# A change to a kernel

A Trainium2 kernel in Tile. Each change is traced through the code before it is run; then its result is given, and at the end why.

## The inputs

From the reference program:

~~~python
D_MODEL = 1024
BATCH = 1
SEQ = 1024
DEPTH = 1
HEAD_DIM = 64
CONV_CH = 256
CONV_WIDTH = 31
N_Q_HEADS = 12
N_KV_HEADS = 4
Q_PER_KV = N_Q_HEADS // N_KV_HEADS
NSA_WIDTH = N_Q_HEADS * HEAD_DIM
MIX_WIDTH = CONV_CH + NSA_WIDTH
KV_WIDTH = N_KV_HEADS * HEAD_DIM
CMP_LEN = 32
CMP_STRIDE = 16
CMP_HIDDEN = 256
SEL_BLOCK = 64
SEL_TOPK = 8
WINDOW = 512
Q_BLOCK = 64
N_BRANCH = 3
FORCED_BONUS = 1000.0
D_FF = -(-8 * D_MODEL // (3 * 256)) * 256
IN_COLS = 2 * CONV_CH + NSA_WIDTH + 6 * KV_WIDTH + N_BRANCH * N_Q_HEADS
EPS = 1e-6
kernel_name = "hymba_conformer_nsa_alibi_trunk"
_drawn_inputs = setup_inputs
def setup_inputs(seed: int = 0) -> dict:
    key = jax.random.key(seed)
    ks = jax.random.split(key, 20)
    f32 = jnp.float32
    def nrm(k, shape, scale):
        return jax.random.normal(k, shape, f32) * scale
    return {
        "x": nrm(ks[0], (BATCH, SEQ, D_MODEL), 1.0),
        "attn_norm": 1.0 + nrm(ks[1], (DEPTH, D_MODEL), 0.05),
        "w_in": nrm(ks[2], (DEPTH, D_MODEL, IN_COLS), D_MODEL ** -0.5),
        "conv_w": nrm(ks[3], (DEPTH, CONV_WIDTH, CONV_CH), CONV_WIDTH ** -0.5),
        "conv_b": nrm(ks[4], (DEPTH, CONV_CH), 0.01),
        "conv_ln_g": 1.0 + nrm(ks[5], (DEPTH, CONV_CH), 0.05),
        "conv_ln_b": nrm(ks[6], (DEPTH, CONV_CH), 0.01),
        "cmp_k_pe": nrm(ks[7], (DEPTH, CMP_LEN, HEAD_DIM), 0.1),
        "cmp_k_w1": nrm(ks[8], (DEPTH, CMP_LEN, HEAD_DIM, CMP_HIDDEN), (CMP_LEN * HEAD_DIM) ** -0.5),
        "cmp_k_w2": nrm(ks[9], (DEPTH, CMP_HIDDEN, HEAD_DIM), CMP_HIDDEN ** -0.5),
        "cmp_v_pe": nrm(ks[10], (DEPTH, CMP_LEN, HEAD_DIM), 0.1),
        "cmp_v_w1": nrm(ks[11], (DEPTH, CMP_LEN, HEAD_DIM, CMP_HIDDEN), (CMP_LEN * HEAD_DIM) ** -0.5),
        "cmp_v_w2": nrm(ks[12], (DEPTH, CMP_HIDDEN, HEAD_DIM), CMP_HIDDEN ** -0.5),
        "w_out": nrm(ks[13], (DEPTH, MIX_WIDTH, D_MODEL), MIX_WIDTH ** -0.5),
        "ffn_norm": 1.0 + nrm(ks[14], (DEPTH, D_MODEL), 0.05),
        "w_gate_up": nrm(ks[15], (DEPTH, D_MODEL, 2 * D_FF), D_MODEL ** -0.5),
        "w_down": nrm(ks[16], (DEPTH, D_FF, D_MODEL), D_FF ** -0.5),
        "final_norm": 1.0 + nrm(ks[17], (D_MODEL,), 0.05),
    }
def setup_inputs(seed=0):
    import zlib
    import numpy as np
    out = dict(_drawn_inputs(seed))
    spreads = {}
    factors = {'conv_b': 8.0,
     'conv_ln_g': 2.922,
     'conv_ln_b': 21.595,
     'cmp_k_pe': 38.743,
     'cmp_v_pe': 2.899}
    for name, (base, spread) in spreads.items():
        noise = np.random.default_rng([zlib.crc32(name.encode()), seed]).standard_normal(out[name].shape)
        drawn = base * np.exp(spread * noise) if base else spread * noise
        out[name] = jnp.asarray(drawn.astype(out[name].dtype))
    for name, factor in factors.items():
        out[name] = (out[name] * factor).astype(out[name].dtype)
    return out
~~~

## The kernel

This version passes the check below. Parts that the changes do not touch are left out, as marked.

~~~python
import itertools
import math
from contextlib import ExitStack, contextmanager
import numpy as np
import concourse.bass as bass
import concourse.tile as tile
from concourse import mybir
from concourse.masks import make_identity
from concourse._compat import with_exitstack
F32 = mybir.dt.float32
F32R = mybir.dt.float32r
AF = mybir.ActivationFunctionType
ALU = mybir.AluOpType
AX = mybir.AxisListType
PSUM = bass.MemoryType.PSUM
P = 128
T = 1024
DM = 1024
NT = T // P
KT = DM // P
CONV = 256
WIDTH = 31
HEADS = 12
GROUPS = 4
REP = HEADS // GROUPS
HD = 64
DFF = 2816
NF = DFF // P
# ... lines 29 to 43 left out
WCH = 1096
# ... lines 45 to 67 left out
ACCS = "zs"
# ... lines 69 to 76 left out
def tile_hymba(ctx: ExitStack, tc, x, attn_norm, w_in, conv_w, conv_b, conv_ln_g, conv_ln_b,
# ... lines 78 to 80 left out
    dve, act, pool, pe, sp = nc.vector, nc.scalar, nc.gpsimd, nc.tensor, nc.sync
# ... lines 82 to 84 left out
    cp = ctx.enter_context(tc.tile_pool(name="const", bufs=1, side="left"))
    wp = ctx.enter_context(tc.tile_pool(name="weights", bufs=3, side="left"))
    ps = ctx.enter_context(tc.tile_pool(name="psum", bufs=4, space=PSUM))
    BANKS = {"s": 2, "t": 3, "o": 1, "z": 2}
    ALL = "".join(c for k in range(3) for c in "stoz" if k < BANKS[c] and c != "z") + "zz"
    def bank(name, tag="z"):
        return ps.tile([P, 512], F32, tag=tag, name=name, bufs=BANKS[tag])
    q_d = tc.dram_tile([2, HEADS * HD, T], F32, name="q_d")
# ... lines 93 to 96 left out
    mix_d = tc.dram_tile([2, DM, T], F32, name="mix_d")
# ... lines 98 to 111 left out
    kc = cp.tile([P, GROUPS, 2, 64], F32R, name="kc")
    vcs = cp.tile([P, GROUPS, 2, HD], F32R, name="vcs")
    base = cp.tile([P, T + 384], F32, name="base")
    MM = 0.216
    def run(gen):
        for _ in gen:
            pass
# ... lines 119 to 122 left out
    class Drive:
        def __init__(self):
            self.t, self.sides = 0.0, []
        def side(self, gen, at=0.0):
# ... lines 127 to 134 left out
        def run(self, main):
            for d in main:
                self.t += d
                for s in list(self.sides):
                    if s[0] <= self.t:
                        self.step(s)
# ... lines 141 to 160 left out
    class Feed:
# ... lines 162 to 166 left out
        def get(self, held=0):
            self.n += 1
            self.ahead(self.n - held + self.depth - 1)
            return self.out[self.n - 1]
    turn = [0, ACCS]
# ... lines 172 to 175 left out
    def load_w(parts, a, b, eng=pool):
        raw = wp.tile([P, WCH], F32, tag="raw", name="w_raw", bufs=2)
        hi = wp.tile([P, WCH], F32R, tag="whi", name="w_hi")
        lo = wp.tile([P, WCH], F32R, tag="wlo", name="w_lo")
# ... lines 180 to 184 left out
        for c, src in parts:
# ... lines 186 to 197 left out
    def norm_rows(dst, src, grow, p, tmp, aside=False):
        ss = p.tile([P, 1], F32, tag="ss", name="ss", bufs=4)
        act.activation(tmp, src, AF.Square, accum_out=ss)
# ... lines 201 to 209 left out
    def transpose_tile(src, hhi, hlo, col, tag="t"):
# ... lines 211 to 217 left out
    py_stack, py = open_pool("conv", "left")
# ... lines 219 to 224 left out
    def t3(shape, dt, name, bufs=3):
# ... lines 226 to 238 left out
    def value_tile(ws, g0, dst, t, behind=False):
# ... lines 240 to 261 left out
    def values(feed, g0, dst, hf):
        ws = [feed.get(), feed.get(1)]
# ... lines 264 to 267 left out
    def x_load(t):
        if t in (4, 5):
            xts.append(p2.tile([P, DM], F32, tag="xt", name="xt", bufs=2))
# ... lines 271 to 287 left out
    turn[1] = ACCS3
    g1 = pa.tile([1, DM], F32, name="g1")
    sp.dma_start(g1, attn_norm)
    one = pa.tile([1, P], F32, name="one")
# ... lines 292 to 306 left out
    first = Feed([lambda c=c: win_chunk(c) for ct in range(2) for c in (CONV + ct * P, ct * P)])
# ... lines 308 to 319 left out
    rows = a4("rows")[:, :P]
# ... lines 321 to 324 left out
    turn[1] = ACCS
# ... lines 326 to 385 left out
    def gemm_t(o, wh, wl, hf):
        n = 0
        for k in range(KT):
            for a, b in ((wh, hhi), (wl, hhi), (wh, hlo)):
                mm(o, a[:, k, :], b[hf][k // 4][:, k % 4, :], start=n == 0, stop=n == 3 * KT - 1)
                n += 1
                yield MM
    def project_d(feed, dst, row, halves, scaled=False):
        wh, wl = feed.get()
        for hf in halves:
            o = acc_bank("zo")
            yield from gemm_t(o, wh, wl, hf)
            zh = p1.tile([P, 512], F32R, tag="zh", name="zh", bufs=2)
            zl = p1.tile([P, 512], F32R, tag="zl", name="zl", bufs=2)
            if scaled:
                sc = qsc[:, row // P:row // P + 1]
                act.mul(zh, o, sc)
                lastlo[0] = dve.scalar_tensor_tensor(zl, o, sc, zh.bitcast(F32), op0=ALU.mult, op1=ALU.subtract)
            else:
                split(zh, zl, o)
            for i, z in ((0, zh), (1, zl)):
                sp.dma_start(dst[i, row:row + P, hf * 512:(hf + 1) * 512], z.bitcast(F32))
    def compress_in(feed, pe_col, out):
        ws = [feed.get(), feed.get(1)]
        xh = pa.tile([P, 8, GROUPS, 68], F32R, tag="xc", name="xh", bufs=2)
        xl = pa.tile([P, 8, GROUPS, 68], F32R, tag="xc", name="xl", bufs=2)
# ... lines 412 to 415 left out
        for hf in range(2):
            for m in range(2):
                wh, wl = ws[m]
                o = acc_bank("zc")
                yield from gemm_t(o, wh, wl, hf)
                for g2 in range(2):
                    for l2 in range(2):
                        src = o[g2 * 64:(g2 + 1) * 64, :].rearrange("p (c j l) -> p j c l", j=8, l=2)[:, :, :, l2]
                        sl = slice(l2 * 64, (l2 + 1) * 64)
                        dh = xh[sl, :, m * 2 + g2, hf * 32:hf * 32 + 32]
                        dl = xl[sl, :, m * 2 + g2, hf * 32:hf * 32 + 32]
                        split(dh, dl, src)
        out.extend((xh, xl))
    def silu(u, th):
        act.activation(th, u, AF.Tanh)
        dve.scalar_tensor_tensor(u, th, 1.0, u, op0=ALU.add, op1=ALU.mult)
    def compress(xh, xl, feed, w2, tag, out):
        hs = [bank("h0", tag), bank("h1", tag)]
        n = 0
        for jc in range(4):
            wh, wl = feed.get()
            if jc == 1:
                w2r = pa.tile([P, 2, HD], F32, tag="w2r", name="w2r")
# ... lines 439 to 449 left out
        for ht in range(2):
            bc = pa.tile([P, 1], F32, tag="bc", name="bc", bufs=2)
            dve.tensor_scalar(bc, hs[ht][:, 64:65], 0.5, None, op0=ALU.mult)
            af, th = [pa.tile([P, 256], F32, tag="af", name="af", bufs=2) for _ in range(2)]
            dve.tensor_scalar(af.rearrange("p (g n) -> p g n", g=GROUPS),
                              hs[ht][:, :264].rearrange("p (g n) -> p g n", g=GROUPS)[:, :, 0:64],
                              0.5, bc, op0=ALU.mult, op1=ALU.add)
            silu(af, th)
            split(ah[:, ht, :], al[:, ht, :], af)
        sp.dma_start(w2r, w2[0].rearrange("(t p) d -> p t d", p=P))
        w2h = pa.tile([P, 2, P], F32R, tag="w2h", name="w2h")
        w2l = pa.tile([P, 2, P], F32R, tag="w2l", name="w2l")
        for c in range(2):
            split(w2h[:, :, c * HD:(c + 1) * HD], w2l[:, :, c * HD:(c + 1) * HD], w2r)
        out.extend((ah, al, w2h, w2l))
    def compress_k(ah, al, w2h, w2l):
        o = bank("kc", "o")
# ... lines 467 to 471 left out
        split(kc[:, :, 0, :], kc[:, :, 1, :], o[:, :256].rearrange("p (g n) -> p g n", g=GROUPS))
    def compress_v(ah, al, w2h, w2l):
        o = bank("vc", "o")
        dup = pa.tile([P, 2, 2, GROUPS, 2, 64], F32R, tag="xc", name="dup", bufs=2)
        dh, dl = dup[:, 0], dup[:, 1]
        for c in range(2):
            for d, a in ((dh, ah), (dl, al)):
                dve.tensor_copy(d[:, :, :, c, :], a.bitcast(F32).rearrange("p t (g n) -> p t g n", g=GROUPS))
        for g in range(GROUPS):
            n = 0
            for ht in range(2):
                for a, b in ((dh, w2h), (dh, w2l), (dl, w2h)):
                    pe.matmul(o[:, g * HD:(g + 1) * HD], a[:, ht, g, :, :], b[:, ht, 0:HD],
                              start=n == 0, stop=n == 5)
                    n += 1
        o3 = o[:, :256].rearrange("p (g d) -> p g d", g=GROUPS)
# ... lines 488 to 490 left out
    def conv_loads():
        return [lambda c=c: win_chunk(c) for ct in range(2) for c in (CONV + ct * P, ct * P)]
    def conv_in(feed, hf, wide=False):
        y = py.tile([P, 2, 30 + 512], F32, tag="y", name="y")
        pool.tensor_copy(y[:, :, 0:30], tail)
        for ct in range(2):
            os = []
            for s in range(2):
                os.append(acc_bank("cv"))
                wh, wl = feed.get()
                yield from gemm_t(os[s], wh, wl, hf)
            sg = p1.tile([P, 512], F32, tag="zh", name="sg", bufs=2)
            act.activation(sg, os[0], AF.Tanh, scale=0.5)
            dve.scalar_tensor_tensor(y[:, ct, 30:], sg, 1.0, os[1], op0=ALU.add, op1=ALU.mult)
# ... lines 505 to 508 left out
    def conv_taps(hf):
        y = ys[hf]
        accs = [py.tile([P, 512], F32, tag="cacc", name="cacc", bufs=2) for _ in range(2)]
        for ct in range(2):
            ac = accs[ct]
            dve.tensor_scalar(ac, y[:, ct, 0:512], cols[:, ct:ct + 1], cols[:, 62 + ct:63 + ct], op0=ALU.mult,
                              op1=ALU.add)
            yield 0.0
            for w0 in range(1, WIDTH, 2):
# ... lines 518 to 522 left out
                for w in range(w0, w0 + 2):
                    c = 2 * (w - w0)
                    dve.scalar_tensor_tensor(ac, y[:, ct, w:w + 512], c2[:, c:c + 1], ac, op0=ALU.mult, op1=ALU.add)
                yield 0.0
        for _ in range(3):
# ... lines 528 to 530 left out
    def conv_tail(hf):
        accs = conv_accs[hf]
        for q4 in range(4):
# ... lines 534 to 545 left out
            dve.tensor_scalar(cn, b[:, :256], mv[:, 0:1], rs, op0=ALU.subtract, op1=ALU.mult)
            for _ in range(2):
# ... lines 548 to 552 left out
            cf, th = [py.tile([P, 2, P], F32, tag="cn", name="cf", bufs=2) for _ in range(2)]
            for ct in range(2):
                dve.tensor_scalar(cf[:, ct, :], b[:, ct * P:(ct + 1) * P], cols[:, 64 + ct:65 + ct],
                                  cols[:, 66 + ct:67 + ct], op0=ALU.mult, op1=ALU.add)
# ... lines 557 to 559 left out
            for i in range(2):
                sp.dma_start(mix_d[i, 0:256, t * P:(t + 1) * P].rearrange("(c p) t -> p c t", p=P), m2[i].bitcast(F32))
# ... lines 562 to 564 left out
    def cmp_stage(g, qt):
        i0 = qt * 2
        qc = t3([P, REP, 256], F32R, "qc", 1)
        for w in range(2):
            sp.dma_start(qc[w * 64:(w + 1) * 64].bitcast(F32),
                         q_d[w, g * 192:(g + 1) * 192, i0 * P:(i0 + 2) * P].rearrange("(r d) t -> d r t", d=HD))
        s = t3([P, 6, 64], F32, "cs", 2)
        s4 = s.rearrange("p (i r) n -> p i r n", r=REP)
        yield 0.0
        for il in range(2):
            sb = bank("sc", "s")
            for r in range(REP):
                pe.matmul(sb[:, r * P:(r + 1) * P], qc[:, r, il * P:(il + 1) * P], kc[:, g], start=True, stop=True)
            sb4 = sb[:, :384].rearrange("p (r c n) -> p r c n", r=REP, c=2)
            dve.tensor_tensor(s4[:, il], sb4[:, :, 0, :], cb[:, i0 + il, :].unsqueeze(1).to_broadcast([P, REP, 64]),
# ... lines 580 to 586 left out
        dve.tensor_tensor(bm.rearrange("p (i r) -> p i r", r=REP), m.rearrange("p (i r) -> p i r", r=REP),
                          slo[:, g * REP:(g + 1) * REP].unsqueeze(1).to_broadcast([P, 2, REP]), op=ALU.mult)
        l = p1.tile([P, 6], F32, tag="cl", name="cl", bufs=3)
        for u in range(6):
            act.activation(s[:, u, :], s[:, u, :], AF.Exp, scale=-SLOPES[g * REP + u % REP], bias=bm[:, u:u + 1],
# ... lines 592 to 594 left out
        pool.tensor_tensor(s, s, l.unsqueeze(2).to_broadcast([P, 6, 64]), op=ALU.mult)
        pg = t3([P, 6, 64], F32, "pg", 2)
        gt = gates[:, i0:i0 + 2, g * 9:(g + 1) * 9].rearrange("p i (r b) -> p i r b", b=3)[:, :, :, 0]
        pool.tensor_tensor(pg.rearrange("p (i r) n -> p i r n", r=REP), s4,
                           gt.unsqueeze(3).to_broadcast([P, 2, REP, 64]), op=ALU.mult)
# ... lines 600 to 606 left out
        for e in range(2):
            src = pt3[e * 64:(e + 1) * 64]
            act.copy(pct[0:64, :, e, :], src)
            dve.tensor_sub(pct[64:128, :, e, :], src, pct[0:64, :, e, :].bitcast(F32))
        sp.dma_start(pc_d[g, qt], pct.bitcast(F32).rearrange("p v e q -> p (v e q)"))
# ... lines 612 to 628 left out
        chosen[g].append(us)
        if qt == 3:
# ... lines 631 to 636 left out
            dve.tensor_scalar(bt, ut[0:16, :], BIG, None, op0=ALU.mult)
            sp.dma_start(bias_d[g], bt)
            done.add(("bias", g))
    chosen = [[] for _ in range(GROUPS)]
    def attention(p, bufs, extra, ratio):
        parts = ((0, 1, 2, 3), (4, 5, 6, 7))
        steps = [(part, g, i, br) for part in range(2) for g in range(GROUPS) for i in parts[part] for br in (1, 0)]
        kt, vt, q2s, pcts, prs, accs, both = {}, {}, {}, {}, {}, {}, {}
# ... lines 645 to 647 left out
        def load_pair(g, i):
            q2 = p.tile([P, REP, 2 * P], F32R, tag="q", name="q2", bufs=bufs["q"])
            for w in range(2):
                sp.dma_start(q2[w * 64:(w + 1) * 64].bitcast(F32),
                             q_d[w, g * 192:(g + 1) * 192, i * P:(i + 2) * P].rearrange("(r d) t -> d r t", d=HD))
            for j in range(2):
                q2s[g, i + j] = [[q2[:, r, j * P:(j + 1) * P]] * 2 for r in range(REP)]
        def load(st):
# ... lines 656 to 658 left out
            if i == parts[part][0]:
                assert not hf or (("kv", g // 2) in done and ("v", g // 2) in done)
                src = (ks_d, kw_d)[br]
                kk = p.tile([P, 2, T], F32R, tag=f"k{br}", name="kt", bufs=bufs["k"])[:, :, :ns * P]
                kf = kk.bitcast(F32)
                sl = src[:, g * 64:(g + 1) * 64, :ns * P].rearrange("w d t -> d w t")
                sp.dma_start(kf[0:64], sl)
                if br == 1 or not hf:
                    sp.dma_start(kf[64:128], sl)
                else:
                    sp.dma_start(kf[64:128, 0, :], sl[:, 0, :])
                    sp.dma_start(kf[64:80, 1, :], hot_d)
                kt[part, g, br] = kk
                vv = p.tile([P, NT, P], F32R, tag=f"v{br}", name="vt", bufs=bufs["v"])[:, :ns, :]
                sp.dma_start(vv.bitcast(F32), (vs_d, vw_d)[br][:ns * P, g, :].rearrange("(k p) d -> p k d", p=P))
                vt[part, g, br] = vv
            if br == 1 and not hf:
# ... lines 676 to 679 left out
                elif i == 3 and g + 1 < GROUPS:
                    load_pair(g + 1, 0)
            elif br == 1:
                cols_i = slice(i * P, (i + 1) * P)
                q2 = p.tile([P, 2, REP, P], F32R, tag="q", name="q2", bufs=bufs["q"])
                qf = q2.bitcast(F32)
                qs = [q_d[w, g * 192:(g + 1) * 192, cols_i].rearrange("(r d) t -> d r t", d=HD) for w in range(2)]
                sp.dma_start(qf[0:64, 0], qs[0])
                sp.dma_start(qf[64:128, 0], qs[1])
                sp.dma_start(qf[0:64, 1], qs[0])
                assert ("bias", g) in done
                il = i - 4
                sp.dma_start(qf[64:80, 1], bias_d[g, :, il * P:(il + 1) * P].unsqueeze(1).to_broadcast([16, REP, P]))
                q2s[g, i] = [[q2[:, w, r, :] for w in range(2)] for r in range(REP)]
        def load_pct(st):
            part, g, i, br = st
            assert ("pc", g, i // 2) in done
            pct = p.tile([P, REP * P], F32R, tag="pct2", name="pct", bufs=2)
            sp.dma_start(pct.bitcast(F32), pc_d[g, i // 2, :, (i % 2) * REP * P:(i % 2 + 1) * REP * P])
            pcts[g, i] = pct
        def scores(st, r):
# ... lines 701 to 707 left out
            cut = {5: 384, 7: 384}.get(nk, 512)
            edges = [0, n] if n <= 512 else [0, cut, n]
            if r == 0:
                prs[st] = [p.tile([P, REP], F32, tag="l3", name="l3", bufs=26)]
# ... lines 712 to 721 left out
            for a, e in zip(edges, edges[1:]):
                s = bank("s", "s")
                sv = s[:, :e - a]
                kk = slice(k0 * P + a, k0 * P + e)
# ... lines 726 to 733 left out
                dve.tensor_tensor_reduce(pr[:, a:e], sv, base[:, t0:t0 + e - a], SLOPES[g * REP + r], m,
# ... lines 735 to 737 left out
            prs[st].append(pr)
            if r == REP - 1:
                pace.append(l3)
                dve.tensor_scalar(l3, l3, 1e-30, None, op0=ALU.max)
                dve.reciprocal(l3, l3)
                for r2 in range(REP):
                    x_ = prs[st][1 + r2][:, :n]
                    c = g * 9 + r2 * 3 + 1 + br
                    pool.tensor_scalar(x_, x_, l3[:, r2:r2 + 1], gates[:, i, c:c + 1], op0=ALU.mult, op1=ALU.mult)
            return dur
        def transposed(st, kk):
            pt = bank("pt", "t")
            for r in range(REP):
                pe.transpose(pt[:, r * P:(r + 1) * P], prs[st][1 + r][:, kk * P:(kk + 1) * P], ident)
            ph = p.tile([P, REP * P], F32R, tag="ph", name="ph", bufs=bufs["ph"])
            pl = p.tile([P, REP * P], F32R, tag="pl", name="pl", bufs=bufs["ph"])
            split(ph, pl, pt[:, :384])
            return ph, pl
        def product(st, kk, ph, pl):
            part, g, i, br = st
            nk = size(st)
            dur = 0.32
            if br == 1 and kk == 0:
                accs[g, i] = bank("o", "o")
                pe.matmul(accs[g, i][:, :384], vcs[:, g], pcts[g, i], start=True, stop=False)
                dur += 0.16
            o = accs[g, i]
            v = vt[part, g, br][:, i + 1 - nk + kk, :]
            last = br == 0 and kk == nk - 1
            pe.matmul(o[:, :384], v, ph, start=False, stop=False)
            pe.matmul(o[:, :384], v, pl, start=False, stop=last)
            if last:
                ou = p.tile([P, 384], F32, tag="ou", name="ou")
                act.copy(ou[64:128, :], o[64:128, :384])
                dve.tensor_tensor(ou[0:64, :], o[0:64, :384], ou[64:128, :], op=ALU.add)
                oh = p.tile([P, 384], F32R, tag="oh", name="oh")
                act.copy(oh[0:64, :], ou[0:64, :])
                pool.tensor_sub(oh[64:128, :], ou[0:64, :], oh[0:64, :].bitcast(F32))
                r0 = CONV + g * 192
                done.add(("mix", g, i))
                for w in range(2):
                    sp.dma_start(mix_d[w, r0:r0 + 192, i * P:(i + 1) * P].rearrange("(r d) t -> d r t", d=HD),
                                 oh[w * 64:(w + 1) * 64, :].bitcast(F32).rearrange("d (r t) -> d r t", r=REP))
            return dur
        LAG = 2
        room = bufs["pr"] // REP
        def fits(n, want):
            used = sum(1 if st[2] >= 4 else 0.5 for st in steps[max(n, 0):want + 1])
            return math.ceil(used) <= room
        cost = [size(st) * 0.97 * (1 + ratio[st[0]]) for st in steps]
        asked = 0
        pend = []
        for n in range(-1, len(steps)):
            phase[:] = [steps[max(n, 0)][0], n]
            want, ahead = n + 2, 0.0
            while want < len(steps) and fits(n, want) and ahead < LEAD:
                ahead += cost[want - 1]
                want += 1
            want = min(want, len(steps))
            todo = [(st, r) for st in steps[asked:want] for r in range(REP)]
            asked = max(asked, want)
            if n < 0:
# ... lines 800 to 805 left out
            for k in range(m):
                if n >= 0:
                    ph, pl = transposed(steps[n], k)
                    yield 0.33
                    pend.append((steps[n], k, ph, pl))
# ... lines 811 to 815 left out
            for fn in extra.get(n, ()):
# ... lines 817 to 826 left out
    def kv_project(feed, hf):
        for m in range(2):
            for dst in (kw_d, ks_d):
                yield from project_d(feed, dst, m * P, (hf,))
    def stages_in(g):
        for qt in range(2):
            gaps = iter(STAGE_GAPS)
            for _ in cmp_stage(g, qt):
                yield next(gaps)
    def taps_in(n):
        taps = conv_taps(0)
        while True:
            with tc.issue_after(lastlo[0].ins):
                if next(taps, None) is None:
                    return
            yield n
    def in_turn(main, others, part):
        others = iter(others)
        for n, d in enumerate(main):
            yield d
            if n % part == part - 1:
                yield from next(others, ())
        for o in others:
            yield from o
# ... lines 851 to 853 left out
    def mixed_in(a, b):
        return [ld for pair in itertools.zip_longest(a, b) for ld in pair if ld]
    kvl = kv_loads()
    first.loads += ([lambda m=m: win_chunk(C_KC + m * P) for m in range(2)] + value_loads(C_VW, 18)
                    + mixed_in(w1_loads(cmp_k_w1), [q_load(m) for m in range(4)]) + [q_load(4), q_load(5)]
                    + [lambda m=m: win_chunk(C_VC + m * P) for m in range(2)] + kvl[:1]
                    + mixed_in(w1_loads(cmp_v_w1), kvl[1:3]) + kvl[3:])
    drive = Drive()
    xk, xv, kk, kv = [], [], [], []
    turn[1] = ACCS1
    drive.side(late_rows())
    drive.run(conv_in(first, 0))
    drive.side(tables(ys[0][:, 1, 30:31], 3.0))
    drive.side(taps_in(2.7))
    drive.run(compress_in(first, 68, xk))
    drive.run(values(first, 18, vw_d, 0))
    drive.run(in_turn(compress(*xk, first, cmp_k_w2, "s", kk),
                      [project_d(first, q_d, m * P, (0,), True) for m in range(4)], 24))
    turn[1] = ACCS2
    drive.run(project_d(first, q_d, 4 * P, (0,), True))
    compress_k(*kk)
    drive.side(more_tables(kc[:, 0, 0, 0:1].bitcast(F32), 3.0))
    drive.side(stages_in(0), drive.t + 4.0)
    drive.run(project_d(first, q_d, 5 * P, (0,), True))
    drive.run(compress_in(first, 84, xv))
    drive.side(stages_in(1))
    drive.run(project_d(first, kw_d, 0, (0,)))
    drive.side(conv_tail(0), drive.t + 10.0)
    drive.side(stages_in(2))
    turn[1] = "t"
    drive.run(in_turn(compress(*xv, first, cmp_v_w2, "z", kv),
                      [project_d(first, dst, r, (0,)) for dst, r in ((ks_d, 0), (kw_d, P))], 24))
    drive.side(stages_in(3))
    drive.run(project_d(first, ks_d, P, (0,)))
    compress_v(*kv)
    p2_stack.close()
    pa_stack.close()
    pc_stack, pc = open_pool("pc", "right")
    turn[1] = "z"
    def fill_b():
        f1 = Feed([q_load(0), q_load(1)] + value_loads(C_VS, 0) + [q_load(2)] + value_loads(C_VW, 18)
                  + [q_load(m) for m in (3, 4, 5)] + kv_loads() + conv_loads())
        for m in (0, 1):
            yield from project_d(f1, q_d, m * P, (1,), True)
        yield from values(f1, 0, vs_d, 1)
        done.add(("q", 0))
        yield from project_d(f1, q_d, 2 * P, (1,), True)
        done.add(("q", 1))
        yield from values(f1, 18, vw_d, 1)
        done.update({("v", 0), ("v", 1)})
        for m in (3, 4):
            yield from project_d(f1, q_d, m * P, (1,), True)
        done.add(("q", 2))
        yield from project_d(f1, q_d, 5 * P, (1,), True)
        done.add(("q", 3))
        for dst in (kw_d, ks_d):
            yield from project_d(f1, dst, 0, (1,))
        done.add(("kv", 0))
        for dst in (kw_d, ks_d):
            yield from project_d(f1, dst, P, (1,))
        done.add(("kv", 1))
        yield from conv_in(f1, 1)
# ... lines 916 to 929 left out
    stages = [(g, qt) for g in range(GROUPS) for qt in (2, 3)]
    extra = {}
    for (g, qt), at in zip(stages, CMP_AT):
        s = cmp_stage(g, qt)
        for dt, fn in ((-CMP_PRE, ask(("q", g) if qt > 1 else None, s)), (0, go_on(s)), (CMP_LAT, go_on(s)),
                       (CMP_LAT, go_on(s)), (CMP_LAT + CMP_LAT2, rest(s))):
            extra.setdefault(at + dt, []).append(fn)
    SETS = ((0, 1, 2, 3), (4, 5, 6, 7))
    x1s, h2, pools, acts = {}, {}, {}, {}
    def out_loads():
        return [lambda kq=kq, ch=ch, c=c: load_w(
            [(0, w_out[0, (kq * 4 + 2 * c) * P:(kq * 4 + 2 * c + 2) * P, ch * 512:(ch + 1) * 512])], 2, 512)
            for kq in range(2) for ch in range(2) for c in range(2)]
    def out_loads_k(p):
        pairs = []
        def load(kt, ch):
            if kt % 2 == 0:
# ... lines 947 to 950 left out
                sp.dma_start(pair, w_out[0, kt * P:(kt + 2) * P, ch * 512:(ch + 1) * 512]
                             .rearrange("(k p) c -> p k c", p=P))
                pairs.append(pair)
            raw = pairs[-1][:, kt % 2, :]
            hi = p.tile([P, 512], F32R, tag="ohi", name="o_hi", bufs=2)
            lo = p.tile([P, 512], F32R, tag="olo", name="o_lo", bufs=2)
            act.copy(hi, raw)
            for c in (0, 256):
                q = slice(c, c + 256)
                pool.tensor_sub(lo[:, q], raw[:, q], hi[:, q].bitcast(F32))
            return hi, lo
        return [lambda kt=kq * 4 + k, ch=ch: load(kt, ch) for kq in (1, 0) for ch in range(2) for k in range(4)]
    def ffn_loads(fp):
        return ([lambda c=c: load_w([(0, w_gate_up[0, :, c:c + P])], KT, P)
                 for f in (2 * fp, 2 * fp + 1) for c in (f * P, DFF + f * P)]
                + [lambda f=f: load_w([(0, w_down[0, f * P:(f + 1) * P, :])], 1, DM) for f in (2 * fp, 2 * fp + 1)])
    def set_in(si, p):
        acts[si] = p
        pairs = [p.tile([P, 2, DM], F32, tag="x1", name="x1", bufs=2) for _ in range(2)]
        x1s[si] = [pairs[j // 2][:, j % 2, :] for j in range(4)]
    def x_in(si, ch):
        h = slice(ch * 512, (ch + 1) * 512)
        for t, x1 in zip(SETS[si], x1s[si]):
            sp.dma_start(x1[:, h], x[0, t * P:(t + 1) * P, h])
    def set_norm(si, p):
        pools[si] = p
        h2[si] = [[p.tile([P, 4, 512], F32R, tag=f"h2{w}", name="h2", bufs=2) for _ in range(2)] for w in range(2)]
    def mixed(si, kq):
        return ("conv", si) in done and all(("mix", g, i) in done for g in range((2, GROUPS)[kq]) for i in SETS[si])
    def mix_in(si, kq, p, tag="act", tokens=True):
        assert mixed(si, kq)
        t0, n = SETS[si][0] * P, len(SETS[si]) * P
        mix = [p.tile([P, 4, n], F32R, tag=tag, name="mix", bufs=2) for _ in range(2)]
        src = [mix_d[w, kq * 512:(kq + 1) * 512, t0:t0 + n].rearrange("(k p) t -> p k t", p=P) for w in range(2)]
        for a, b in ((0, 1), (1, 2), (2, 4)):
            for w in range(2):
                if tokens:
                    sp.dma_start(mix[w][:, :, a * P:b * P].bitcast(F32), src[w][:, :, a * P:b * P])
                else:
                    sp.dma_start(mix[w][:, a:b, :].bitcast(F32), src[w][:, a:b, :])
        return mix
    def out_proj(feed, si, tags, mix, ch):
        ws = [feed.get(), feed.get(1)]
        for t, x1 in enumerate(x1s[si]):
            o = bank("wo", tags[t % len(tags)])
            n = 0
            for k in range(4):
                wh, wl = ws[k // 2]
                for a, b in ((0, wh), (0, wl), (1, wh)):
                    pe.matmul(o, mix[a][:, k, t * P:(t + 1) * P], b[:, k % 2, :], start=n == 0, stop=n == 11)
                    n += 1
                    yield MM
            xs = x1[:, ch * 512:(ch + 1) * 512]
            dve.tensor_tensor(xs, o, xs, op=ALU.add)
    def out_proj_k(feed, si, tags):
        for kq in (1, 0):
            mix = mix_in(si, kq, acts[si], tokens=False)
            feed.ahead(feed.n + 2)
# ... lines 1009 to 1012 left out
            for ch in range(2):
                os = [bank("wo", tags[t % len(tags)]) for t in range(len(x1s[si]))]
                for k in range(4):
                    wh, wl = feed.get()
                    for t, o in enumerate(os):
                        for n, (a, b) in enumerate(((0, wh), (0, wl), (1, wh))):
                            pe.matmul(o, mix[a][:, k, t * P:(t + 1) * P], b, start=k == 0 and n == 0,
                                      stop=k == 3 and n == 2)
                            yield MM
                for o, x1 in zip(os, x1s[si]):
                    xs = x1[:, ch * 512:(ch + 1) * 512]
                    dve.tensor_tensor(xs, o, xs, op=ALU.add)
    def load_row(row, vec):
        sp.dma_start(row, vec.partition_broadcast(P))
    def norm_space(p):
        a, b = [p.tile([P, 2, DM], F32, tag="act", name="rows", bufs=2) for _ in range(2)]
        return a[:, 0, :], (a[:, 1, :], b[:, 0, :], b[:, 1, :])
    normed = []
    def ffn_norm_in(si, tag, grow=None):
        row, xns = norm_space(acts[si])
        if grow is None:
            grow = row
            load_row(grow, ffn_norm[0])
        for t, x1 in enumerate(x1s[si]):
            xn = xns[t % 3]
            norm_rows(xn, x1, grow, pools[si], xn, si == 1)
            yield 4.0
            normed[:] = transpose_tile(xn, h2[si][0], h2[si][1], t * P, tag)
            yield 0.9
    banks, splits = [0], []
    def next_bank(name, tags):
        banks[0] += 1
        return bank(name, tags[banks[0] % len(tags)])
    def act_split(aw, f2, af):
        splits[:] = split(aw[:, 0, f2, :], aw[:, 1, f2, :], af)
    def up_part(feed, sets, tags, aws):
        for f2 in range(2):
            gu = {si: [] for si in sets}
            for s in range(2):
                wh, wl = feed.get()
                for si in sets:
                    o = next_bank("gu", tags)
                    gu[si].append(o)
                    n = 0
                    for k in range(KT):
                        for w, h in ((wh, 0), (wl, 0), (wh, 1)):
                            pe.matmul(o, w[:, k, :], h2[si][h][k // 4][:, k % 4, :], start=n == 0,
                                      stop=n == 3 * KT - 1)
                            n += 1
                            yield MM
            for si in sets:
                af = pools[si].tile([P, 512], F32, tag="af", name="af", bufs=1 + si)
                act.activation(af, gu[si][0], AF.Silu)
                dve.tensor_tensor(af, gu[si][1], af, op=ALU.mult)
                act_split(aws[si], f2, af)
    adds = []
    def down_part(wd, sets, tags, aws, end=False):
        for si in sets:
            for t, x1 in enumerate(x1s[si]):
                cuts = [0, 512, DM]
                if end and SETS[si][t] == NT - 1:
                    cuts = [0, 512, 768, DM]
                parts = [slice(c, c2) for c, c2 in zip(cuts, cuts[1:])]
                for ch, h in enumerate(parts):
                    o = next_bank("dn", tags)[:, :h.stop - h.start]
                    n = 0
                    for k in range(2):
                        wh, wl = wd[k]
                        for a, b in ((0, wh), (0, wl), (1, wh)):
                            pe.matmul(o, aws[si][:, a, k, t * P:(t + 1) * P], b[:, 0, h], start=n == 0, stop=n == 5)
                            n += 1
                            yield MM
                    added = dve.tensor_tensor(x1[:, h], o, x1[:, h], op=ALU.add)
                    adds.append(added)
                    if end:
                        norm_out(si, t, ch, parts, added)
    def down_lead(wd, si, aws):
        def product(o, k, t, ch):
            wh, wl = wd[k]
            for n, (a, b) in enumerate(((0, wh), (0, wl), (1, wh))):
                pe.matmul(o, aws[si][:, a, k, t * P:(t + 1) * P], b[:, 0, ch * 512:(ch + 1) * 512],
                          start=k == 0 and n == 0, stop=k == 1 and n == 2)
                yield MM
        sums = [(t, ch) for t in range(len(x1s[si])) for ch in range(2)]
        for group in (sums[:6], sums[6:7], sums[7:]):
            os = [next_bank("dn", ALL) for _ in group]
            for k in range(2):
                for o, (t, ch) in zip(os, group):
                    yield from product(o, k, t, ch)
                    if k == 1:
                        xs = x1s[si][t][:, ch * 512:(ch + 1) * 512]
                        dve.tensor_tensor(xs, o, xs, op=ALU.add)
    def new_aws(sets):
        return {si: acts[si].tile([P, 2, 2, 512], F32R, tag="act", name="aw", bufs=2) for si in sets}
    def ffn(feed, sets, tags):
        aws = new_aws(sets)
        yield from up_part(feed, sets, tags, aws)
        yield 3.0
        wd = [feed.get(), feed.get(1)]
        yield from down_part(wd, sets, tags, aws)
    def half(si, w, kh, th):
        return h2[si][w][kh][:, :, th * 256:(th + 1) * 256]
    def wino_terms(si, tmps):
# ... lines 1116 to 1118 left out
        def less(dst, src, kh, th):
            dve.tensor_sub(dst, src, val(0, kh, th))
            dve.tensor_sub(dst, dst, val(1, kh, th))
        def from_(dst, kh, th, src, behind):
            for b, op in zip(behind, (0, 1)):
                with tc.issue_after(b.ins):
                    if op == 0:
                        dve.tensor_sub(dst, val(0, kh, th), src)
# ... lines 1127 to 1130 left out
        a = adds[-8:]
# ... lines 1132 to 1135 left out
    def wino_split(si, p, sums):
        def term(src):
            h, l = [p.tile([P, 4, 256], F32R, tag="term", name="term", bufs=8) for _ in range(2)]
            split(h, l, src)
            return h, l
        t1, t2, t3, t4 = [term(src) for src in sums]
        b11, b21, b22 = [tuple(half(si, w, kh, th) for w in range(2)) for kh, th in ((0, 0), (1, 0), (1, 1))]
        return b11, t1, t2, b21, t3, b22, t4
    def cut(p, src, tag, n):
        h, l = [p.tile([P, src.shape[1], P], F32R, tag=tag + w, name="w_" + tag, bufs=n) for w in ("h", "l")]
        splits[:] = act.copy(h, src), dve.tensor_sub(l, src, h.bitcast(F32))
        return h, l
    def wino_raw(f, g, u):
        for r, c in ((g, f * P), (u, DFF + f * P)):
            sp.dma_start(r, w_gate_up[0, :, c:c + P].rearrange("(k p) c -> p k c", p=P))
# ... lines 1151 to 1163 left out
    def wino_load(f, p, q, raws=None, sums=None):
        if raws is None:
            raw = wp.tile([P, WCH], F32, tag="raw", name="g_raw", bufs=2)[:, :KT * P]
            raws = wino_raw(f, raw.rearrange("p (k c) -> p k c", k=KT),
                            (p, pd)[f % 2 == 0].tile([P, KT, P], F32, tag="uraw", name="u_raw"))
# ... lines 1169 to 1172 left out
        for s in sums or wino_sums(raw, uraw, q):
            w.append(cut(p, s, "s", 6))
# ... lines 1175 to 1178 left out
    def some(gen, n):
        for _ in range(n):
            if next(gen, None) is None:
                return
    def wino_up(ws, terms, aw, f2, down, p, tags, between):
        y, z, a = [next_bank(n, tags)[:, :256] for n in ("yy", "zz", "aa")]
        c22 = p.tile([P, 256], F32, tag="c", name="c22", bufs=2)
        def product(m, o, fresh):
            wh, wl = ws[m]
            hh, hl = terms[m]
            n = 0
            for k in range(4):
                for w, h in ((wh, hh), (wl, hh), (wh, hl)):
                    pe.matmul(o, w[:, k, :], h[:, k, :], start=fresh and n == 0, stop=n == 11,
                              skip_group_check=not fresh)
                    n += 1
        af = pd.tile([P, 512], F32, tag="af", name="af", bufs=2)
        product(0, y, True)
        act.copy(af[:, :256], y)
# ... lines 1198 to 1201 left out
        act.copy(af[:, 256:], y)
        product(3, a, True)
        dve.tensor_tensor(af[:, :256], a, af[:, :256], op=ALU.add)
# ... lines 1205 to 1208 left out
        dve.tensor_tensor(af[:, 256:], z, af[:, 256:], op=ALU.add)
        act.activation(af, af, AF.Silu)
        some(down, between[2])
        product(6, y, False)
        dve.tensor_tensor(af[:, :256], y, af[:, :256], op=ALU.mult)
        dve.tensor_tensor(af[:, 256:], c22, af[:, 256:], op=ALU.mult)
        act_split(aw, f2, af)
# ... lines 1216 to 1222 left out
    def wino_ffn(fps, p, terms, ahead, down, behind):
        loads = [lambda f=2 * fp + f2: wino_load(f, p, pd) for fp in fps for f2 in range(2)][1:]
        def down_load(f, own):
# ... lines 1226 to 1228 left out
            sp.dma_start(raw, w_down[0, f * P:(f + 1) * P, :])
            return [x.rearrange("p (o k) c -> p o (k c)", o=1)
                    for x in cut(p, raw.rearrange("p (k c) -> p k c", c=P), "g", 2)]
        for fp in fps:
            aws = new_aws((1,))
            wd = []
            for f2 in range(2):
                if loads and len(ahead) < 2:
                    with issue_after(behind):
                        ahead.append(loads.pop(0)())
                    behind = []
                end = fp == fps[-1] and f2 == 1
                if fp != fps[0]:
                    wd.append(down_load(2 * fp + f2, not end))
                wino_up(ahead.pop(0), terms, aws[1], f2, down, p, ALL, (6, 3, 3) if end else (6, 6, 6))
            run(down)
            if fp == fps[0]:
                ahead.append(loads.pop(0)())
                wd = [down_load(2 * fp + f2, True) for f2 in range(2)]
            down = down_part(wd, (1,), ALL, aws, fp == fps[-1])
        run(down)
    def norm_out(si, t, ch, parts, added):
# ... lines 1251 to 1253 left out
        p, x1, tt, half = last["p"], x1s[si][t], SETS[si][t], parts[ch]
        end, final, grow = tt >= NT - 2, tt == NT - 1, last["grow"]
        if ch == 0:
            last["xn"] = p.tile([P, DM], F32, tag="term", name="xo", bufs=8)
            last["sq"] = p.tile([P, DM], F32, tag="term", name="sq", bufs=8) if end else last["xn"]
            last["ss"] = [p.tile([P, 1], F32, tag="fs", name="fs", bufs=8) for _ in parts]
        xn, ss = last["xn"], last["ss"]
        sq = act.activation(last["sq"][:, half], x1[:, half], AF.Square, accum_out=ss[ch])
        def by_act(x_, r_, h):
            act.mul(x_[:, h], x_[:, h], r_)
        def by_dve(x_, from_, r_, h):
            dve.scalar_tensor_tensor(x_[:, h], from_[:, h], r_, grow[:, h], op0=ALU.mult, op1=ALU.mult)
        def store(t0, x_, h, by=sp):
            by.dma_start(out[0, t0 * P:(t0 + 1) * P, h], x_[:, h])
        def scale_of(ss0, ss1):
            rs = p.tile([P, 1], F32, tag="rs", name="rs", bufs=4)
            mean = dve.scalar_tensor_tensor(rs, ss1, 1.0 / DM, ss0, op0=ALU.mult, op1=ALU.add)
            pool.tensor_tensor(rs, rs, mhalf, op=ALU.pow)
            return rs, mean
        if ch == 0:
            if tt == NT - 2:
                dve.tensor_tensor(xn[:, half], x1[:, half], grow[:, half], op=ALU.mult)
            dve.tensor_scalar(ss[0], ss[0], 1.0 / DM, EPS, op0=ALU.mult, op1=ALU.add)
            return
        if ch < len(parts) - 1:
            dve.scalar_tensor_tensor(ss[0], ss[ch], 1.0 / DM, ss[0], op0=ALU.mult, op1=ALU.add)
            return
        if tt == NT - 2:
            last["late"] = xn, x1, ss
            return
        lo, hi = (slice(0, 448), slice(448, DM)) if final else (slice(0, 512), slice(512, DM))
        if final:
            x0, x01, ss0 = last["late"]
            with tc.issue_after(added.ins):
                r0, mean = scale_of(*ss0)
            with tc.issue_after(mean.ins):
                dve.tensor_tensor(xn[:, lo], x1[:, lo], grow[:, lo], op=ALU.mult)
            rs, mean = scale_of(ss[0], ss[ch])
            with tc.issue_after(sq.ins):
                by_act(x0, r0, slice(0, 512))
            store(tt - 1, x0, slice(0, 512))
            with tc.issue_after(mean.ins):
                by_dve(x0, x01, r0, slice(512, DM))
            store(tt - 1, x0, slice(512, DM))
            by_act(xn, rs, lo)
        else:
            rs, _ = scale_of(ss[0], ss[ch])
            act.mul(xn[:, lo], x1[:, lo], rs)
            pool.tensor_mul(xn[:, lo], xn[:, lo], grow[:, lo])
        store(tt, xn, lo, act if final else sp)
        by_dve(xn, x1, rs, hi)
        store(tt, xn, hi)
    last = {}
    feed = Feed(out_loads() + [ld for fp in range(NF // 2) for ld in ffn_loads(fp)])
    FT = ["z"]
    def fill_all():
        yield from fill_b()
        while not mixed(0, 0):
            yield -1.0
        mix = mix_in(0, 0, pm)
        set_in(0, pm)
        x_in(0, 0)
        x_in(0, 1)
        yield LEAD_C
        yield from out_proj(feed, 0, "z", mix, 0)
        while not mixed(0, 1):
            yield -1.0
        p1_stack.close()
        last["p3"], p = open_pool("p3", "left")
        mix2 = mix_in(0, 1, p, "h21")
        yield from out_proj(feed, 0, "z", mix, 1)
        yield MIXLAT
        for ch in range(2):
            yield from out_proj(feed, 0, "z", mix2, ch)
        set_norm(0, p)
        yield from ffn_norm_in(0, "z")
        for n in range(NF // 2):
            if n == NF // 2 - 1:
                ahead_of_form()
            yield from ffn(feed, (0,), FT)
    def ahead_of_form():
        assert not out_left
        early["raws"] = wino_raw(2, base[:, :KT * P].rearrange("p (k c) -> p k c", k=KT),
                                 pd.tile([P, KT, P], F32, tag="uraw", name="u_raw"))
        early["terms"] = wino_terms(1, [acts[1].tile([P, 2, DM], F32, tag="act", name="terms", bufs=2)
                                        for _ in range(2)])
        with issue_after(normed):
            early["sums"] = list(wino_sums(*early["raws"], pd))
    early, out_left = {}, [1]
    def second(p):
# ... lines 1344 to 1347 left out
        yield from out_proj_k(Feed(out_loads_k(p), 2), 1, ALL[:6])
        yield from ffn_norm_in(1, "t", grow)
        out_left.clear()
    BUFS = dict(k=1, v=1, q=2, pr=9, ph=3)
    def conv_rest():
        yield from conv_taps(1)
        yield from conv_tail(1)
    fill, slow = fill_all(), conv_rest()
    with ExitStack():
        drive.run(itertools.islice(fill, FIRST_B))
        drive.rest()
        weave(attention(pc, BUFS, extra, (RATIO_B, RATIO_C)), fill, (RATIO_B, RATIO_C), slow=slow)
        run(slow)
        pc_stack.close()
        pd_stack, pd = open_pool("pd", "right")
        weave(second(pd), fill, RATIO_D, LEAD_D)
        feed.loads += ffn_loads(0)
        FT[:] = ALL
        run(fill)
    last["p3"].close()
    p5_stack, last["p"] = open_pool("p5", "right")
    terms = wino_split(1, last["p"], early["terms"])
    two = acts[0].tile([P, 2, DM], F32, tag="act", name="rows", bufs=2)
    load_row(two[:, 0, :], final_norm)
    for t, x1 in enumerate(x1s[0]):
        norm_rows(x1, x1, two[:, 0, :], pools[1], two[:, 1, :])
        gone = sp.dma_start(out[0, t * P:(t + 1) * P, :], x1)
    aws = new_aws((1,))
    ups = up_part(feed, (1,), ALL, aws)
    some(ups, 3 * KT)
    pm_stack.close()
    py_stack.close()
    p4_stack, p4 = open_pool("p4", "left")
    feed.ahead(len(feed.loads))
    run(ups)
    behind = [gone] + splits
    with issue_after([gone]):
        ahead = [wino_load(2, p4, pd, early["raws"], early["sums"])]
    wd = [feed.get(), feed.get(1)]
    with tc.manual_schedule(engines={mybir.EngineType.PE}):
        down = down_part(wd, (1,), ALL, aws)
# ... lines 1389 to 1396 left out
def kernel(**inputs):
# ... lines 1398 to 1400 left out
    from concourse import mybir as _mybir
    from concourse.bass_utils import run_bass_kernel_spmd as _run
    nc = _bacc.Bacc("TRN2", target_bir_lowering=False, num_devices=1)
    arrays, args = {}, []
    for name in _INS:
        a = _np.ascontiguousarray(inputs[name])
        arrays[f"in_{name}_dram"] = a
        args.append(nc.dram_tensor(f"in_{name}_dram", a.shape, _mybir.dt.from_np(a.dtype), kind="ExternalInput").ap())
    for i, (shape, dtype) in enumerate(_OUTS):
        dt = _mybir.dt.from_np(_np.dtype(dtype))
        args.append(nc.dram_tensor(f"out_{i}_dram", shape, dt, kind="ExternalOutput").ap())
# ... lines 1412 to 1416 left out
~~~

## The check

Each version is built for the chip and then run in the instruction-level simulator with its race detector on. The run must end, and the outputs must be finite and agree with the reference within bounds. A version can fail by a data race, a semaphore race, a deadlock, NaN or inf, wrong values, a read of memory that it has not written, or a refusal by the build. The simulator fills memory that was never written with NaN and refuses most reads of bytes that still belong to an earlier tile. Tile gives a tile its slot at its first write; tiles of one tag take their slots in the order in which the code first writes them, while other ready work may be reordered; a deadlock over slots is found when the kernel is built.

## Change 1, to the kernel above

~~~diff
--- before.py
+++ after.py
@@ -1045,7 +1045,42 @@
         return bank(name, tags[banks[0] % len(tags)])
     def act_split(aw, f2, af):
         splits[:] = split(aw[:, 0, f2, :], aw[:, 1, f2, :], af)
+    LOWER, UPPER = slice(0, HD), slice(HD, P)
+    def row_tiles(outs, pairs, n):
+        for m in range(n):
+            for first in range(2):
+                for o, rows in ((outs[first], LOWER), (outs[1 - first], UPPER)):
+                    a, b = pairs[o is outs[1]](m)
+                    pe.matmul(o, a[rows], b[rows], start=m == 0 and first == 0, stop=m == n - 1 and first == 1,
+                              skip_group_check=True)
+            yield 2 * MM
+    def up_rows(feed, si, tags, aws):
+        for f2 in range(2):
+            ws = [feed.get(), feed.get(1)]
+            gu = [next_bank("gu", tags) for _ in range(2)]
+            def operands(s, m):
+                k, c = divmod(m, 3)
+                return ws[s][c == 1][:, k, :], h2[si][c == 2][k // 4][:, k % 4, :]
+            yield from row_tiles(gu, [lambda m, s=s: operands(s, m) for s in range(2)], 3 * KT)
+            af = pools[si].tile([P, 512], F32, tag="af", name="af", bufs=1 + si)
+            act.activation(af, gu[0], AF.Silu)
+            dve.tensor_tensor(af, gu[1], af, op=ALU.mult)
+            act_split(aws[si], f2, af)
+    def down_rows(wd, si, tags, aws):
+        for t, x1 in enumerate(x1s[si]):
+            os = [next_bank("dn", tags) for _ in range(2)]
+            def operands(ch, m):
+                k, c = divmod(m, 3)
+                return aws[si][:, c == 2, k, t * P:(t + 1) * P], wd[k][c == 1][:, 0, ch * 512:(ch + 1) * 512]
+            yield from row_tiles(os, [lambda m, ch=ch: operands(ch, m) for ch in range(2)], 6)
+            for ch, o in enumerate(os):
+                h = slice(ch * 512, (ch + 1) * 512)
+                adds.append(dve.tensor_tensor(x1[:, h], o, x1[:, h], op=ALU.add))
+    in_rows = []
     def up_part(feed, sets, tags, aws):
+        if in_rows and sets == (0,):
+            yield from up_rows(feed, 0, tags, aws)
+            return
         for f2 in range(2):
             gu = {si: [] for si in sets}
             for s in range(2):
@@ -1067,6 +1102,9 @@
                 act_split(aws[si], f2, af)
     adds = []
     def down_part(wd, sets, tags, aws, end=False):
+        if in_rows and sets == (0,):
+            yield from down_rows(wd, 0, tags, aws)
+            return
         for si in sets:
             for t, x1 in enumerate(x1s[si]):
                 cuts = [0, 512, DM]
@@ -1363,6 +1401,7 @@
         weave(second(pd), fill, RATIO_D, LEAD_D)
         feed.loads += ffn_loads(0)
         FT[:] = ALL
+        in_rows.append(True)
         run(fill)
     last["p3"].close()
     p5_stack, last["p"] = open_pool("p5", "right")
~~~

### Trace

1. The hunks in order.
- Hunk 1 adds `LOWER, UPPER = slice(0, HD), slice(HD, P)`, `row_tiles`, `up_rows`, `down_rows`, the list `in_rows` and a branch in `up_part`. It touches PSUM banks from `next_bank`, the weight tags `whi`/`wlo`, `h2`, `aws`, `af`, `x1s` and `adds`.
- Hunk 2 adds the matching branch in `down_part` for `sets == (0,)`.
- Hunk 3 sets `in_rows` after `FT[:] = ALL`, before `run(fill)`.

2. Is the new path reached? `fill_all` ends in `ffn(feed, (0,), FT)` for n = 0..10, as `NF // 2` = 11. The branch is tested when an `up_part` or `down_part` generator starts. Any such call begun inside `run(fill)` takes the row path. How far `weave(second(pd), fill, ...)` advances `fill` is in lines left out. The printed lines point to a remainder: `FT[:] = ALL` is placed for `run(fill)`, and `ahead_of_form` asserts `not out_left`, which holds only once `second` has ended. So trip n = 10 is expected to start after that, in row form. Calls with `(1,)` keep the old code.

3. Do both pairs of a new call get several banks? `FT` is `ALL` by then. k=0 gives "sto", k=1 gives "st", k=2 gives "t", then "zz": `ALL` = "stosttzz", 8 entries over 8 banks. Consecutive picks are (s,t), (t,o), (o,s), (s,t), (t,t), (t,z), (z,z), (z,s). Tag t has 3 slots and z has 2, so each pair can be live at once. If a `ffn` call straddles the flag, `tags` is the same list object `FT` and already holds `ALL`. No slot cycle follows from the pair.

4. `row_tiles` run by hand, with A = `outs[0]`, B = `outs[1]`.
- m=0, first=0: A gets rows 0:64, start True; B gets rows 64:128, start True.
- m=0, first=1: B gets rows 0:64, start False; A gets rows 64:128, start False.
- m=1, first=0: A rows 0:64; B rows 64:128. first=1: B rows 0:64; A rows 64:128.
- last m (23 for up, 5 for down), first=1: B lower and A upper carry stop.

The issued order is A-low, B-up, B-low, A-up, A-low, B-up, and so on. Each bank receives each half once per m.

5. Is the arithmetic the same? `pairs[o is outs[1]]` indexes by a bool: 0 for A, 1 for B. In `up_rows`, `divmod(m, 3)` gives c=0: `ws[s][0]`, `h2[si][0]`, which is (wh, hi); c=1: (wl, hi); c=2: (wh, lo). That equals `((wh, 0), (wl, 0), (wh, 1))`. m=13 gives k=4, c=1: `wl[:, 4, :]` with `h2[0][0][1][:, 0, :]`. In `down_rows` c=0 is (aws hi, wh), c=1 (aws hi, wl), c=2 (aws lo, wh), matching `((0, wh), (0, wl), (1, wh))`, for k = 0, 1. `c == 2` as a tile index is a bool, which Python treats as an integer; how the tile's indexing treats it is not printed. Splitting the contraction 128 = 64 + 64 leaves the sum the same up to rounding order.

6. Do the start flags clear the right bits? Each bank has one start, on its first write, covering all 128 output partitions and 512 columns. Later writes find the bits set and add. A and B are different banks, so B's start cannot clear A's bits. The accumulation is sound taken in issue order.

7. Are the operands legal? `a[rows]` is [64, 128] and `b[rows]` is [64, 512], both float32r in SBUF, both starting at partition 0 or both at partition 64. The output starts at PSUM partition 0 and fills one 2 KiB bank. The Trainium skill's page "TensorE: Matmul & The Clock Gate" states that the row position of a tile comes from where `lhsT` and `rhs` start, at 0/32/64/96. So LOWER is row tile 0 and UPPER is row tile 64. The same page states that matmuls in distinct row groups run concurrently, starting a few nanoseconds apart, though they start and end in program order.

8. Do two row tiles write one bank together? From step 4, instruction 2 is B-up and instruction 3 is B-low: neighbours on the PE queue, same bank B, all four quadrants, different row tiles. Instructions 4 and 5 are A-up and A-low, the same pattern on bank A. The alternation separates only the two matmuls within one `first` trip; across trips the bank repeats while the row tile flips. The Trainium skill's page "PSUM — Partial Sum Buffer" states that different row tiles may not access one bank at the same time, that software has to synchronise them, and that such writes to one bank and quadrant were measured to raise the collision error at 4 or more columns. Here each matmul writes 512 columns.

9. Does anything order B-up before B-low? Between them the code has no wait, drain or other-engine dependency. Tile gives two TensorE instructions on one bank queue order only, and that order is not enough across row tiles, because start order and end order do not prevent overlap in time. `skip_group_check=True` concerns the accumulation group and adds no semaphore. Reordering by the scheduler does not help: every bank takes 24 lower and 24 upper writes in up form, alternating in its own chain low, up, low, up for A and up, low, up, low for B. Even A-low (1) and A-up (4) have only queue order between them. The conflict is present from m=0 of the first row call, on each schedule.

10. Weight slots. `up_rows` holds two weight pairs with `feed.get(), feed.get(1)`. `get(held=1)` calls `ahead(self.n - held + self.depth - 1)`, the same horizon as the first `get`, so no extra load is asked for while both are held. With 3 slots of `whi`/`wlo`, two are held and at most one is prefetched if depth is the default sized to 3 slots; that default is in lines left out. The order of `ffn_loads` is gate, up per f, so `ws[0]` is gate and `ws[1]` is up, as `Silu` on `gu[0]` needs.

11. The epilogues. `af` and the adds read banks fully written by the group, and Tile orders those cross-engine reads. `down_rows` appends 2 adds per t, 8 per call, as before, so `adds[-8:]` in `wino_terms` sees the same count. No new SBUF tile shape appears, and no block with waits is removed.

12. Weighing. Values, flags, shapes and slots close in steps 3, 5, 6, 7, 10 and 11. One fault remains, from steps 8 and 9: adjacent TensorE writes from row tiles 0 and 64 into one PSUM bank with queue order alone, first at B-up followed by B-low in the first row-form call. A refusal at build over the bool index or the partial-row float32r operands is possible but not shown by printed lines. The version is expected to build and then fail as a PSUM bank conflict reported by the race detector.

Verdict before the run: it fails with a data race (chance of passing: 30 in 100).

### Result

The version failed with a data race.

~~~text
PsumBankConflict: PSUM bank conflict (core 0): PE WRITE(dn_12467) and the earlier PE WRITE(dn_12467) both use PSUM bank 7, partitions 0-31, and nothing orders them: the earlier instruction is PE instruction #5499 and engine PE is only synchronized with PE instructions through #5457. PSUM collision: two Tensor Engine matmuls from different row tiles (stationary operands at SBUF partitions 64 and 0, tiling mode 64x128) write the same PSUM bank quadrant (partitions 0-127 and 0-127) without ordering. The PE array runs different row tiles of one tiling mode concurrently; on trn2 this is NRT error 1004 (PSUM_COLLISION) at 4 or more fp32 columns per matmul and silently wrong sums at 1-2 columns.
Prior Instruction I-12469 :  PE Matmult out=[dt.float32@dn_12467_set:[[512, 128], [1, 512]]] in=[dt.float32r@w_hi_12350_set+70656:[[1096, 64], [1, 512]], dt.float32r@aw_12224_set+131072:[[2048, 64], [1, 128]]] start_tensor_calc=True stop_tensor_calc=False tile_size=(64, 128) tile_position=(64, 0) 
Current Instruction I-12470 :  PE Matmult out=[dt.float32@dn_12467_set:[[512, 128], [1, 512]]] in=[dt.float32r@w_hi_12350_set+512:[[1096, 64], [1, 512]], dt.float32r@aw_12224_set:[[2048, 64], [1, 128]]] start_tensor_calc=False stop_tensor_calc=False tile_size=(64, 128) tile_position=(0, 0) 
~~~

## Trying a fix

Steps 8 and 9 found this fault: `dn_12467` is bank B at m=0, offset 512 being ch 1, with B-up at row position 64 followed by B-low at 0. PE knows PE only through #5457, before #5499. Each row half needs its own bank, summed afterwards, in both callers.

~~~diff
--- before.py
+++ after.py
@@ -1047,34 +1047,38 @@
         splits[:] = split(aw[:, 0, f2, :], aw[:, 1, f2, :], af)
     LOWER, UPPER = slice(0, HD), slice(HD, P)
-    def row_tiles(outs, pairs, n):
+    def row_tiles(outs, operands, n):
         for m in range(n):
-            for first in range(2):
-                for o, rows in ((outs[first], LOWER), (outs[1 - first], UPPER)):
-                    a, b = pairs[o is outs[1]](m)
-                    pe.matmul(o, a[rows], b[rows], start=m == 0 and first == 0, stop=m == n - 1 and first == 1,
-                              skip_group_check=True)
-            yield 2 * MM
+            a, b = operands(m)
+            for o, rows in zip(outs, (LOWER, UPPER)):
+                pe.matmul(o, a[rows], b[rows], start=m == 0, stop=m == n - 1)
+            yield MM
     def up_rows(feed, si, tags, aws):
         for f2 in range(2):
             ws = [feed.get(), feed.get(1)]
-            gu = [next_bank("gu", tags) for _ in range(2)]
+            gu = [[next_bank("gu", tags) for _ in range(2)] for _ in range(2)]
             def operands(s, m):
                 k, c = divmod(m, 3)
                 return ws[s][c == 1][:, k, :], h2[si][c == 2][k // 4][:, k % 4, :]
-            yield from row_tiles(gu, [lambda m, s=s: operands(s, m) for s in range(2)], 3 * KT)
+            for s in range(2):
+                yield from row_tiles(gu[s], lambda m, s=s: operands(s, m), 3 * KT)
             af = pools[si].tile([P, 512], F32, tag="af", name="af", bufs=1 + si)
-            act.activation(af, gu[0], AF.Silu)
-            dve.tensor_tensor(af, gu[1], af, op=ALU.mult)
+            act.copy(af, gu[0][0])
+            dve.tensor_tensor(af, gu[0][1], af, op=ALU.add)
+            act.activation(af, af, AF.Silu)
+            dve.tensor_tensor(gu[1][0], gu[1][0], af, op=ALU.mult)
+            dve.tensor_tensor(af, gu[1][1], af, op=ALU.mult)
+            dve.tensor_tensor(af, gu[1][0], af, op=ALU.add)
             act_split(aws[si], f2, af)
     def down_rows(wd, si, tags, aws):
         for t, x1 in enumerate(x1s[si]):
-            os = [next_bank("dn", tags) for _ in range(2)]
             def operands(ch, m):
                 k, c = divmod(m, 3)
                 return aws[si][:, c == 2, k, t * P:(t + 1) * P], wd[k][c == 1][:, 0, ch * 512:(ch + 1) * 512]
-            yield from row_tiles(os, [lambda m, ch=ch: operands(ch, m) for ch in range(2)], 6)
-            for ch, o in enumerate(os):
+            for ch in range(2):
+                os = [next_bank("dn", tags) for _ in range(2)]
+                yield from row_tiles(os, lambda m, ch=ch: operands(ch, m), 6)
                 h = slice(ch * 512, (ch + 1) * 512)
-                adds.append(dve.tensor_tensor(x1[:, h], o, x1[:, h], op=ALU.add))
+                dve.tensor_tensor(x1[:, h], os[0], x1[:, h], op=ALU.add)
+                adds.append(dve.tensor_tensor(x1[:, h], os[1], x1[:, h], op=ALU.add))
     in_rows = []
     def up_part(feed, sets, tags, aws):
~~~

Each bank now takes one row tile per group, and its reuse waits for the Vector or Scalar reads of the earlier group. Four live up banks fit every window of `stosttzz` within 2, 3, 1 and 2 slots. No Vector instruction has two PSUM inputs, no SBUF tile is added, and `adds` still gains 8. Left over are scheduling around the longer epilogue, rounding, and the in-place PSUM product. These look small. Chance of passing: 85 in 100.

The patched version passed the check.

The run confirms that the patched version builds, meets the reference and raises no bank conflict; it was not run on a chip. It cures the fault: each bank's group stays in one row tile, and the two tiles can still overlap. It gives up the pairing of two outputs and adds Scalar and Vector work on PSUM. Whether `up_rows` ran rests on the left-out `weave`, so its hunks are not proven alone.

## Why change 1 failed

The rule: matmuls of different row tiles of one tiling mode run concurrently and may not write one bank quadrant without synchronisation. The message states it, and the Trainium skill's page "PSUM — Partial Sum Buffer" agrees. A chip would be harmed too (not run).

Before the change these lines were safe because the matmuls of `up_part` and `down_part` contract all 128 rows: no second row tile wrote the bank, and queue order sufficed.

The trace in hindsight. Steps 8 and 9 decided it, and both hold: they named B-up followed by B-low on one bank with only queue order between them.

The results settle step 12's doubts: the bool index and the 64-row float32r operands built. The first conflict came in `down_rows`; step 9 named no caller for it. An `ffn` call likely ran its `up_part` in the old form before `in_rows.append(True)`; where it stood depends on the left-out `weave`. Step 10 rested on the left-out `Feed` depth, and no slot deadlock arose at build.

The failing version's values, argued in steps 5 and 6, were not compared. The patched version keeps the operand terms of step 5 and agrees with the reference, which supports them for the `down_rows` calls that ran; its start flags are its own.

To carry over. When a change makes matmuls use different row tiles, list the writes to each PSUM bank and quadrant with their row tile and tiling mode: two row tiles of one tiling mode writing one bank quadrant need a wait or an explicit drain between them, since PE queue order does not keep them apart; otherwise give each its own bank. Alternating between two banks does not help if each bank still receives both halves.
